# A change to a kernel

A Trainium2 kernel in Tile for eight cores. Each change is traced through the code before it is run; then its result is given, and at the end why.

## The inputs

From the reference program:

~~~python
D_MODEL = 2048
BATCH = 1
SEQ = 256
DEPTH = 1
CHUNK = 64
Q_BLOCK = 128
EPS = 1e-6
SB_HEADS = 4
HEAD_DIM = 128
SB_WIDTH = SB_HEADS * HEAD_DIM
FOX_HEADS = 4
FOX_WIDTH = FOX_HEADS * HEAD_DIM
SSM_HEAD_DIM = 64
SSM_HEADS = 16
SSM_INNER = SSM_HEADS * SSM_HEAD_DIM
SSM_GROUPS = 2
SSM_STATE = 128
CONV_WIDTH = 4
SSM_CONV_DIM = SSM_INNER + 2 * SSM_GROUPS * SSM_STATE
N_BRANCH = 3
IN_PROJ_SIZES = (SB_WIDTH, SB_WIDTH, SB_WIDTH,
                 FOX_WIDTH, FOX_WIDTH, FOX_WIDTH, FOX_HEADS,
                 SSM_INNER, SSM_CONV_DIM, SSM_HEADS,
                 N_BRANCH * D_MODEL)
IN_PROJ_WIDTH = sum(IN_PROJ_SIZES)
N_EXPERTS = 16
N_EXPERT_GROUPS = 4
EXPERTS_PER_GROUP = N_EXPERTS // N_EXPERT_GROUPS
TOPK_GROUPS = 1
TOP_K = 2
D_FF_EXPERT = 1024
kernel_name = 'hybrid_sb_fox_ssd_moe_encoder'
~~~

## The kernel

This version passes the check below. Parts that the changes do not touch are left out, as marked.

~~~python
import numpy as np
import concourse.bass as bass
import concourse.tile as tile
from concourse import mybir
F32 = mybir.dt.float32
BF = mybir.dt.bfloat16
AF = mybir.ActivationFunctionType
OP = mybir.AluOpType
AX = mybir.AxisListType
CORES = ("core_a", "core_b", "hbm")
GROUPS = [list(range(8))]
P = 128
T = 256
D = 2048
KT = 16
EPS = 1e-6
NEG = -1e30
CAP = 64
def input_shard_spec():
    return {
        "w_e_gate": (None, CORES, None, None),
        "w_e_up": (None, CORES, None, None),
# ... lines 23 to 35 left out
def _tables():
    i = np.arange(P)
    ident = np.eye(P, dtype=np.float32)
# ... lines 39 to 41 left out
    slots = np.tile(np.arange(T, dtype=np.float32)[None, :], (P, 1))
    pair = (np.arange(4)[None, :] < np.arange(4)[:, None]).astype(np.float32).reshape(1, 16)
    pair = np.tile(pair, (P, 1))
# ... lines 45 to 57 left out
KEEP = ("gates", "rows", "pay1a", "pay1s", "x2", "x2T", "hh", "hl")
NW = 11
NW2 = 3
DEPTH = 4
def kernel(tc, ins, outs):
    nc = tc.nc
    out_ap = outs[0]
    pid = nc.partition_id()
# ... lines 66 to 69 left out
    NSH = shared_np.shape[1]
    NPC = percore_np.shape[2]
    ctx = []
    def pool(name, bufs=1, **kw):
        cm = tc.tile_pool(name=name, bufs=bufs, **kw)
        p = cm.__enter__()
        ctx.append(cm)
        return p
    cst = pool("cst")
# ... lines 79 to 81 left out
    wts = pool("wts", bufs=NW)
    hcm = tc.tile_pool(name="hpool", bufs=1)
    hpool = hcm.__enter__()
# ... lines 85 to 87 left out
    def open_scratch(name, **kw):
        cm = tc.tile_pool(name=name, bufs=1, **kw)
        cur[0] = cm.__enter__()
        return cm
# ... lines 92 to 94 left out
    class _Wk:
        def tile(self, shape, dt, name, bufs=2):
            seen[name] = seen.get(name, 0) + 1
            return cur[0].tile(shape, dt, name=f"{name}_{seen[name]}", tag=name, bufs=bufs)
    wk = _Wk()
    cnt = [0]
    def sb(shape, dt=F32, name=None, p=None, tag=None):
        cnt[0] += 1
        n = f"{name or 't'}_{cnt[0]}"
        if p is None:
            p = act if (name in KEEP or (tag or "").startswith("R")) else cur[0]
        return p.tile(shape, dt, name=n, tag=tag or n)
    def ps(shape=(P, 512), dt=F32, name="ps"):
        cnt[0] += 1
        return psp.tile(list(shape), dt, name=f"{name}_{cnt[0]}", tag="bank")
    def psbig(name):
        cnt[0] += 1
        return psb.tile([P, 512], F32, name=f"{name}_{cnt[0]}", tag="big")
    wcnt = [0]
    def wslot(name, p=None):
        cnt[0] += 1
        wcnt[0] += 1
        return (p or wts).tile([P, 4096], BF, name=f"{name}_{cnt[0]}", tag="w")
    mm = nc.tensor.matmul
    V = nc.vector
    S = nc.scalar
    G = nc.gpsimd
    TT = V.tensor_tensor
    TS = V.tensor_scalar
    STT = V.scalar_tensor_tensor
    def split(hi, lo, src):
        S.copy(hi, src)
        TT(lo, src, hi, OP.subtract)
    def sigm(dst, src):
        TS(dst, src, -1.0, 40.0, OP.mult, OP.min)
        S.activation(dst, dst, AF.Exp)
        S.activation(dst, dst, AF.Ln, bias=1.0)
        S.activation(dst, dst, AF.Exp, scale=-1.0)
    loads = []
    def after(inst, prev, why):
        tc.add_manual_dep(
            inst.ins, prev.ins.name,
            mybir.DependencyInfo(mybir.DependencyClass.Sync, mybir.DependencyReason.DATA), reason=why,
        )
    def behind(inst, prev):
        tc.add_manual_dep(
            inst.ins, prev.ins.name,
            mybir.DependencyInfo(mybir.DependencyClass.NoSync, mybir.DependencyReason.DATA), reason="issue order",
        )
    def wload(dst, src, gate=None):
        inst = nc.sync.dma_start(out=dst, in_=src)
        if len(loads) >= DEPTH:
            after(inst, loads[-DEPTH], "pace")
        if gate is not None:
            after(inst, gate, "exchange first")
        loads.append(inst)
        return inst
    def load2(wv, src, n=4, gate=None):
        m = wv.shape[1] // n
        for i in range(n):
            wload(wv[:, i * m : (i + 1) * m], src[:, i * m : (i + 1) * m], gate)
            gate = None
# ... lines 157 to 161 left out
    def load_ada(j, w=None):
        w = w or wslot("ada")
        load2(w[:].rearrange("p (k c) -> p k c", k=KT), w_ada_v[:, :, bass.ds(pid * 256 + j * D, 256)])
        ada_w[j] = w
    x_b = sb([P, 2, D], BF, "x_b")
# ... lines 167 to 179 left out
    prm_b = sb([P, 32], BF, "prm_b", cst)
# ... lines 181 to 184 left out
    onesb = sb([P, P], BF, "onesb", cst)
# ... lines 186 to 188 left out
    ident = shr[:, 0:128]
# ... lines 190 to 193 left out
    iota = shr[:, 512:768]
    pairm = shr[:, 768:784]
    identb = sb([P, P], BF, "identb", cst)
    V.tensor_copy(identb[:], shb_[:, 0:128])
    upsb = sb([P, P], BF, "upsb", cst)
# ... lines 199 to 201 left out
    goff = pid // 4 * 128
    def wcols(dst, off, n, gate=None):
        return wload(dst, w_in_v[:, :, bass.ds(off, n)], gate)
    w_qk = wslot("w_qk")
# ... lines 206 to 222 left out
    mod = sb([P, 6, 2], F32, "mod", cst)
    mt = [sb([P, 4], F32, f"mt{j}", cst) for j in range(6)]
    def ada(j):
        wv = ada_w[j][:].rearrange("p (k c) -> p k c", k=KT)
        mp = ps(name="mp")
        for ct in range(2):
            for k in range(KT):
                mm(mp[:, 2 * ct : 2 * ct + 2], lhsT=wv[:, k, ct * 128 : ct * 128 + 128], rhs=cond[:, k, :], start=(k == 0), stop=(k == KT - 1))
        V.tensor_copy(mt[j][:], mp[:, 0:4])
        mtv = mt[j][:].rearrange("p (c s) -> p c s", s=2)
        TT(mod[:, j, :], mtv[:, :, 0], mtv[:, :, 1], OP.add)
        TT(mod[:, j, :], mod[:, j, :], bada_b[:, j, :], OP.add)
    am = sb([P, 4], F32, "am", cst)
    ssx = sb([P, 2], F32, "ssx", cst)
    for t in range(2):
        junk = wk.tile([P, D], BF, name="junk", bufs=1)
# ... lines 239 to 243 left out
    def row_bc(dst, cols):
        for i, cl in enumerate(cols):
            dg = wk.tile([P, P], F32, name="diag")
            TS(dg[:], ident, cl, None, OP.mult)
            mm(dst[:, i * 128 : (i + 1) * 128], lhsT=ones, rhs=dg[:], start=True, stop=True)
# ... lines 249 to 257 left out
    def xn_pair(k2):
        cnt[0] += 1
        xt = psb.tile([P, 2, T], BF, name=f"xt_{cnt[0]}", tag="big")
        for i in range(2):
            k = 2 * k2 + i
            for t in range(2):
                nc.tensor.transpose(xt[:, i, t * 128 : (t + 1) * 128], x_b[:, t, k * 128 : (k + 1) * 128], identb[:])
        TT(xn[:, 2 * k2 : 2 * k2 + 2, :], xt[:], rrow[:], OP.mult)
# ... lines 266 to 273 left out
    with tc.collective(replica_groups=GROUPS, shared_outs=[mcol[:]], sems=1) as cc:
        n = cc.remote_dma_broadcast_einops(mcol[:], am[:], remote_sem=cc.sems[0], repeat="R p f -> S p R f")
        cc.wait_inc(cc.sems[0], n, acquire=[mcol[:]])
    pcr_b = sb([P, NPC], BF, "pcr_b", hpool)
    smalls = []
    class _Late:
        def dma_start(self, out, in_):
            smalls.append((out, in_))
    def flush(n):
        for _ in range(min(n, len(smalls))):
            o_, i_ = smalls.pop(0)
            nc.sync.dma_start(out=o_, in_=i_)
# ... lines 286 to 300 left out
    wcols(qkv_[:, :, 128:256], qoff + 512, 128, amr)
    cw = ins["conv_w"][0]
    for ti, off in enumerate((pid * 128, goff + 1024, goff + 1280)):
        g.dma_start(out=prm_b[:, 2 + ti * 5 : 6 + ti * 5], in_=cw[:, bass.ds(off, 128)].rearrange("w p -> p w"))
        g.dma_start(out=prm_b[:, 6 + ti * 5 : 7 + ti * 5], in_=col(ins["conv_b"][0][bass.ds(off, 128)]))
    g.dma_start(out=prm_b[:, 17:18], in_=col(ins["g_ssm_norm"][0]))
    for h in range(2):
        g.dma_start(out=prm_b[h * 64 : (h + 1) * 64, 18:19], in_=ins["d_skip"][0:1, h : h + 1].partition_broadcast(64))
    g.dma_start(out=prm_b[:, 24:26], in_=ins["g_norm_ffn"][0].rearrange("(k p) -> p k", p=P))
    br_b = sb([P, 16], BF, "br_b", cst)
    g.dma_start(out=br_b[:], in_=ins["b_router"][:].partition_broadcast(P))
    wr_b = sb([P, 2, 16], BF, "wr_b", cst)
    g.dma_start(out=wr_b[:], in_=ins["w_router"][:, :].rearrange("(k p) e -> p k e", p=P))
    xs_b = sb([P, 2, 256], BF, "xs_b", cst)
    g.dma_start(out=xs_b[:], in_=ins["x"][0][:, bass.ds(pid * 256, 256)].rearrange("(t p) d -> p t d", p=P))
    wcols(w_v[:, :, 0:128], qoff + 1024, 128)
    flush(3)
    wcols(xbv_[:, :, 0:128], pid * 128 + 4100, 128)
    flush(3)
    wcols(xbv_[:, :, 128:256], goff + 5124, 128)
    flush(3)
    wcols(czv_[:, :, 0:128], goff + 5380, 128)
    flush(3)
    wcols(czv_[:, :, 128:256], pid * 128 + 3076, 128)
    flush(3)
    ada_s = [wslot("ada") for _ in range(3)]
    w_g = []
    for b in range(3):
        w = wslot("w_g")
        load2(w[:].rearrange("p (k c) -> p k c", k=KT), w_in_v[:, :, bass.ds(pid * 256 + 5652 + b * D, 256)])
        flush(3)
        w_g.append(w)
    hh = sb([P, KT, T], BF, "hh", hpool, tag="hh")
    hl = sb([P, KT, T], BF, "hl", hpool, tag="hl")
    for k in range(KT):
        r, j = k // 2, k % 2
        hf = wk.tile([P, T], F32, name="hf", bufs=4)
# ... lines 338 to 345 left out
    prm = sb([P, 32], F32, "prm", cst)
    br = sb([P, 16], F32, "br", cst)
    wr = sb([P, 2, 16], F32, "wr", cst)
    def cols_units(pt, c0, wv, w0, n):
        for k in range(KT):
            for ci in range(n):
                for hi, hx in enumerate((hh, hl)):
                    mm(
                        pt[:, c0 + ci * 256 : c0 + ci * 256 + 256], lhsT=wv[:, k, w0 + ci * 128 : w0 + ci * 128 + 128], rhs=hx[:, k, :],
                        start=(k == 0 and hi == 0 and ci == 0 and c0 == 0), stop=(k == KT - 1 and hi == 1), skip_group_check=True,
                    )
            yield n / 2
    def v_units(pv):
        for k in range(KT):
            for t in range(2):
                for hi, hx in enumerate((hh, hl)):
                    mm(
                        pv[:, t * 131 : t * 131 + 131], lhsT=hx[:, k, t * 128 : t * 128 + 128], rhs=w_v[:, k, 0:131],
                        start=(k == 0 and hi == 0 and t == 0), stop=(k == KT - 1 and hi == 1), skip_group_check=True,
                    )
            yield 0.6
    chains = []
    def pump(gen):
        for w in gen:
            for ch in chains:
                ch[1] -= w
                while ch[0] is not None and ch[1] <= 0:
                    with tc.high_priority():
                        try:
                            ch[1] += next(ch[0])
                        except StopIteration:
                            ch[0] = None
    def drain():
        while any(ch[0] is not None for ch in chains):
            for ch in chains:
                if ch[0] is not None:
                    try:
                        next(ch[0])
                    except StopIteration:
                        ch[0] = None
    pay1a = sb([P, 512], BF, "pay1a", act, tag="pay1a")
    pay1sf = sb([P, 258], F32, "pay1s", act, tag="pay1s")
    pay1s = pay1sf[:].bitcast(BF)
    rcv1a = sb([P, 8, 512], BF, "rcv1a", tag="R1a")
    rcv1sf = sb([P, 8, 258], F32, "rcv1s", tag="R1b")
    rcv1s = rcv1sf[:].bitcast(BF)
    vf = sb([P, 2, 131], F32, "vf")
    def att_chain(pqk, pv):
        sq = sb([P, 512], F32, "sq", tag="s1")
        S.activation(sq[:], pqk[:], AF.Square)
        q_k = sb([P, 512], F32, "q_k")
        V.tensor_copy(q_k[:], pqk[:])
        behind(V.tensor_copy(pcr[:], pcr_b[:]), hl_last)
        behind(V.tensor_copy(prm[:, 0:2], prm_b[:, 0:2]), hl_last)
        behind(V.tensor_copy(prm[:, 19:24], prm_b[:, 19:24]), hl_last)
        gq = sb([P, 2], F32, "gq", cst)
        TS(gq[:], prm[:, 0:2], isfox, issb, OP.mult, OP.add)
        TS(gq[:, 0:1], gq[:, 0:1], float(128 ** -0.5), None, OP.mult)
        yield 3
        rp = ps(name="rp")
        mm(rp[:], lhsT=ones, rhs=sq[:], start=True, stop=True)
        rq = sb([P, 512], F32, "rq", tag="s2")
        TS(rq[:], rp[:], 1.0 / 128, EPS, OP.mult, OP.add)
        S.activation(rq[:], rq[:], AF.Ln)
        S.activation(rq[:], rq[:], AF.Exp, scale=-0.5)
        TS(rq[:], rq[:], isfox, issb, OP.mult, OP.add)
        for i in range(2):
            STT(q_k[:, i * 256 : i * 256 + 256], q_k[:, i * 256 : i * 256 + 256], gq[:, i : i + 1], rq[:, i * 256 : i * 256 + 256], OP.mult, OP.mult)
        yield 8
        V.tensor_copy(vf[:].rearrange("p t f -> p (t f)"), pv[:, 0:262])
        fcol = sb([P, 2], F32, "fcol", cst)
        for t in range(2):
            TS(fcol[:, t : t + 1], vf[:, t, 128:129], prm[:, 23:24], isfox, OP.add, OP.mult)
        fb = sb([P, 384], F32, "fb")
        yield 3
        fp = ps(name="fp")
        row_bc(fp, [fcol[:, 0:1], fcol[:, 1:2]])
        S.mul(fb[:, 0:128], fp[:, 1:129], -1.0)
        S.mul(fb[:, 128:383], fp[:, 1:256], -1.0)
        V.memset(fb[:, 383:384], 0.0)
        yield 4
        zp = ps(name="zp")
        mm(zp[:, 0:128], lhsT=q_k[:, 0:128], rhs=q_k[:, 256:384], start=True, stop=True)
        mm(zp[:, 128:384], lhsT=q_k[:, 128:256], rhs=q_k[:, 256:512], start=True, stop=True)
        zf = sb([P, 384], F32, "zf")
# ... lines 431 to 433 left out
        ab = sb([P, 384], F32, "ab", tag="s2")
# ... lines 435 to 470 left out
        with tc.collective(replica_groups=GROUPS, shared_outs=[rcv1a[:]], sems=1) as cc:
            n = cc.remote_dma_broadcast_einops(rcv1a[:], pay1a[:], remote_sem=cc.sems[0], repeat="R p f -> S p R f")
            cc.wait_inc(cc.sems[0], n, acquire=[rcv1a[:]])
    xa = sb([P, 4, T], F32, "xa")
    def ssm_chain(pxb, pcc, pcz):
# ... lines 476 to 512 left out
        V.memset(cv[:, :, 0:3], 0.0)
        S.copy(cv[:, 1, 3:259], pxb[:, 256:512])
        S.copy(cv[:, 0, 3:259], pxb[:, 0:256])
        sg = sb([P, 4, T], F32, "sg")
        def conv(ti, en):
            b0 = 2 + ti * 5
            en.tensor_scalar(xa[:, ti, :], cv[:, ti, 3:259], prm[:, b0 + 3 : b0 + 4], prm[:, b0 + 4 : b0 + 5], OP.mult, OP.add)
            for w in range(3):
                en.scalar_tensor_tensor(xa[:, ti, :], cv[:, ti, w : w + 256], prm[:, b0 + w : b0 + w + 1], xa[:, ti, :], OP.mult, OP.add)
            sigm(sg[:, ti], xa[:, ti])
            TT(xa[:, ti], xa[:, ti], sg[:, ti], OP.mult)
        V.tensor_copy(prm[:, 2:19], prm_b[:, 2:19])
        V.tensor_copy(prm[:, 24:26], prm_b[:, 24:26])
        conv(1, V)
        conv(0, V)
        yield 9
        S.copy(cv[:, 2, 3:259], pcc[:, 0:256])
        conv(2, V)
        yield 10
        gp = ps(name="gp")
        mm(gp[:, 0:256], lhsT=xa[:, 1, 0:128], rhs=xa[:, 2, :], start=True, stop=True)
        mm(gp[:, 256:384], lhsT=xa[:, 1, 128:256], rhs=xa[:, 2, 128:256], start=True, stop=True)
        gm = sb([P, 384], F32, "gm")
        TT(gm[:, 0:128], gp[:, 0:128], upi, OP.mult)
# ... lines 537 to 568 left out
        with tc.collective(replica_groups=GROUPS, shared_outs=[rcv1sf[:]], sems=1) as cc:
            n = cc.remote_dma_broadcast_einops(rcv1sf[:], pay1sf[:], remote_sem=cc.sems[0], repeat="R p f -> S p R f")
            cc.wait_inc(cc.sems[0], n, acquire=[rcv1sf[:]])
    ew = {}
    eplan = [(w, e, q) for e in range(2) for w in ("w_e_gate", "w_e_up") for q in range(4)]
    eplan += [("w_e_down", e, q) for q in range(4) for e in range(2)]
    enext = [0]
    def eload(n, p=None, gate=None, slot=None):
        for _ in range(n):
            w, e, q = eplan[enext[0]]
            enext[0] += 1
            s = slot if slot is not None else wslot("we", p)
            if w == "w_e_down":
                v = s[:].rearrange("p (f d) -> p f d", f=8)
                src = ins[w][0, e].rearrange("(f p) d -> p f d", p=P)[:, :, q * 512 : q * 512 + 512]
            else:
                v = s[:].rearrange("p (k f) -> p k f", k=KT)
                src = ins[w][0, e].rearrange("(k p) f -> p k f", p=P)[:, :, q * 256 : q * 256 + 256]
            load2(v, src, gate=gate)
            ew[w, e, q] = v
    gates = sb([P, 3, 2, T], F32, "gates", act, tag="gates")
    def gate_units(b, ci):
        pg = psbig("pg")
        yield from cols_units(pg, 0, w_g[b][:].rearrange("p (k c) -> p k c", k=KT), ci * 128, 1)
        sigm(gates[:, b, ci, :], pg[:, 0:256])
    pqk, pv, pxb, pcc, pcz = (psbig(n) for n in ("pqk", "pv", "pxb", "pcc", "pcz"))
    flush(99)
    load_ada(2, ada_s[0])
    load_ada(4, ada_s[1])
    load_ada(3, ada_s[2])
    load_ada(5)
    w_br = wslot("w_br")
    wbr = w_br[:].rearrange("p (k c) -> p k c", k=KT)
    wload(wbr[:, 0:4, :], ins["w_branch_sb"][0].rearrange("(k p) c -> p k c", p=P))
    wload(wbr[:, 4:8, :], ins["w_branch_fox"][0].rearrange("(k p) c -> p k c", p=P))
    wload(wbr[:, 8:16, :], ins["w_branch_ssm"][0].rearrange("(k p) c -> p k c", p=P))
    pump(cols_units(pqk, 0, qkv_, 0, 2))
    w_o = wslot("w_o")
    wov = w_o[:].rearrange("p (k c) -> p k c", k=KT)
    load2(wov, ins["w_out"][0].rearrange("(k p) c -> p k c", p=P))
# ... lines 609 to 614 left out
    pump(cols_units(pcz, 0, czv_, 128, 1))
    eload(1)
    for ci in range(2):
        pump(gate_units(0, ci))
    ada(2)
    ada(4)
    eload(2)
    pump(gate_units(1, 0))
    ada(3)
    eload(2)
    pump(gate_units(1, 1))
    eload(1)
    V.tensor_copy(br[:], br_b[:])
    V.tensor_copy(wr[:], wr_b[:])
    drain()
    mid.__exit__(None, None, None)
    cur[0] = pool("late", reuse_waits="tile")
    wts2 = pool("wts2", bufs=NW2, reuse_waits="tile")
    eload(NW2, wts2)
    ssum = sb([P, 2], F32, "ssum", cst)
    mg = sb([P, 2, T], F32, "mg", tag="mg")
    pay2 = sb([P, 2, 2, T], BF, "pay2")
    rcv2 = [sb([P, 8, 512], BF, "rcv2", tag=f"R2{c}") for c in "ab"]
    def branch_mm(bp, c0, kk0, kk1, ci, first):
        for kk in range(kk0, kk1):
            for hi in range(2):
                if kk < 8:
                    rhs = rcv1a[:, kk, hi * 256 : hi * 256 + 256]
                else:
                    rhs = rcv1s[:, kk - 8, hi * 256 : hi * 256 + 256]
                mm(
                    bp[:, c0 : c0 + 256], lhsT=wbr[:, kk, ci * 128 : ci * 128 + 128], rhs=rhs,
                    start=(first and kk == kk0 and hi == 0), stop=(kk == kk1 - 1 and hi == 1), skip_group_check=True,
                )
    def ssm_norm_row():
        V.tensor_reduce(ssum[:], rcv1sf[:, :, 256:258].rearrange("p r t -> p t r"), AX.X, OP.add)
        TS(ssum[:], ssum[:], 1.0 / 1024, EPS, OP.mult, OP.add)
        S.activation(ssum[:], ssum[:], AF.Ln)
        S.activation(ssum[:], ssum[:], AF.Exp, scale=-0.5)
        sdg = sb([P, 2, P], F32, "sdg")
        for t in range(2):
            TS(sdg[:, t, :], ident, ssum[:, t : t + 1], None, OP.mult)
        srp = ps(name="srp")
        for t in range(2):
            mm(srp[:, t * 128 : t * 128 + 128], lhsT=ones, rhs=sdg[:, t, :], start=True, stop=True)
        srow = sb([P, T], F32, "srow")
        S.copy(srow[:], srp[:, 0:T])
        return srow
    def branch_a(ci):
        bp = psbig("bp")
        branch_mm(bp, 0, 0, 4, ci, True)
        branch_mm(bp, 256, 4, 8, ci, False)
        TT(mg[:, ci, :], gates[:, 0, ci, :], bp[:, 0:256], OP.mult)
        TT(gates[:, 1, ci, :], gates[:, 1, ci, :], bp[:, 256:512], OP.mult)
        TT(mg[:, ci, :], mg[:, ci, :], gates[:, 1, ci, :], OP.add)
    def branch_b(ci):
        bp2 = psbig("bp2")
        branch_mm(bp2, 0, 8, 16, ci, True)
        TT(gates[:, 2, ci, :], gates[:, 2, ci, :], srow[:], OP.mult)
        TT(gates[:, 2, ci, :], gates[:, 2, ci, :], bp2[:, 0:256], OP.mult)
        TT(mg[:, ci, :], mg[:, ci, :], gates[:, 2, ci, :], OP.add)
        split(pay2[:, ci, 0, :], pay2[:, ci, 1, :], mg[:, ci, :])
    pump(gate_units(2, 0))
    with tc.high_priority():
        srow = ssm_norm_row()
    branch_a(0)
    branch_b(0)
    pump(gate_units(2, 1))
    eload(1)
    eload(1, slot=sb([P, 4096], BF, "we_hh", hpool, tag="hh"))
    eload(1, slot=sb([P, 4096], BF, "we_hl", hpool, tag="hl"))
    branch_a(1)
    branch_b(1)
    with tc.collective(replica_groups=GROUPS, shared_outs=[rcv2[0][:], rcv2[1][:]], sems=2) as cc:
        ns = []
        for ci in range(2):
            ns.append(cc.remote_dma_broadcast_einops(
                rcv2[ci][:], pay2[:, ci].rearrange("p s t -> p (s t)"), remote_sem=cc.sems[ci], repeat="R p f -> S p R f"
            ))
        for ci in range(2):
            cc.wait_inc(cc.sems[ci], ns[ci], acquire=[rcv2[ci][:]])
    x2T = sb([P, 2, T], F32, "x2T")
    xsq = sb([P, 2, T], F32, "xsq", tag="mg")
# ... lines 698 to 701 left out
    wra = sb([P, 2, 16], F32, "wra", cst)
    rows = sb([P, 256], F32, "rows")
    xT = sb([P, 2, T], F32, "xT", cst)
    def misc():
        ada(5)
        STT(af[:], mod[:, 4, :], 1.0, prm[:, 24:26], OP.add, OP.mult)
        for ci in range(2):
            TS(wra[:, ci, :], wr[:, ci, :], af[:, ci : ci + 1], None, OP.mult)
        xtp = ps((P, 512), BF, name="xtp")
        for ci in range(2):
            for t in range(2):
                nc.tensor.transpose(xtp[:, ci * 256 + t * 128 : ci * 256 + t * 128 + 128], xs_b[:, t, ci * 128 : ci * 128 + 128], identb[:])
        S.copy(xT[:].rearrange("p c t -> p (c t)"), xtp[:])
        shb = sb([P, 2, P], F32, "shb")
        for ci in range(2):
            TS(shb[:, ci, :], ones, mod[:, 3, ci : ci + 1], None, OP.mult)
        lpc = ps(name="lpc")
        for ci in range(2):
            mm(lpc[:, 0:16], lhsT=shb[:, ci, :], rhs=wr[:, ci, :], start=(ci == 0), stop=(ci == 1))
        V.tensor_copy(pay3f[:, 34:50], lpc[:, 0:16])
        V.tensor_copy(pay3f[:, 50:52], mod[:, 3, :])
        rb = ps(name="rb")
        row_bc(rb, [mod[:, 5, 0:1], mod[:, 5, 1:2]])
        S.copy(rows[:], rb[:, 0:256])
    for ci in range(2):
        if ci == 1:
            misc()
        for di in range(2):
            for r in range(8):
                for hi in range(2):
# ... lines 732 to 734 left out
                    )
    eload(3)
    for c in "ab":
        eload(1, slot=sb([P, 4096], BF, "we_r2", act, tag=f"R2{c}"))
    lp = ps(name="lp")
    for di in range(2):
# ... lines 741 to 758 left out
    rcv3 = sb([P, 8, 512], BF, "rcv3b", tag="R1a")
    with tc.collective(replica_groups=GROUPS, shared_outs=[rcv3f[:], rcv3[:]], sems=2) as cc:
        n0 = cc.remote_dma_broadcast_einops(rcv3f[:], pay3f[:], remote_sem=cc.sems[0], repeat="R p f -> S p R f")
        n1 = cc.remote_dma_broadcast_einops(
            rcv3[:], pay3b[:].rearrange("p t c -> p (t c)"), remote_sem=cc.sems[1], repeat="R p f -> S p R f"
        )
        cc.wait_inc(cc.sems[0], n0, acquire=[rcv3f[:]])
        cc.wait_inc(cc.sems[1], n1, acquire=[rcv3[:]])
    x2 = sb([P, 2, 256], F32, "x2")
    xtk = ps((P, 2, 256), F32, name="xtk")
    for t in range(2):
        for di in range(2):
            nc.tensor.transpose(xtk[:, t, di * 128 : di * 128 + 128], x2T[:, di, t * 128 : t * 128 + 128], ident)
    S.copy(x2[:], xtk[:])
    lsum = sb([P, 50], F32, "lsum", cst)
    V.tensor_reduce(lsum[:], rcv3f[:, :, 0:50].rearrange("p r f -> p f r"), AX.X, OP.add)
    rst = sb([P, 2], F32, "rst", cst)
    TS(rst[:], lsum[:, 32:34], 1.0 / D, EPS, OP.mult, OP.add)
    S.activation(rst[:], rst[:], AF.Ln)
    S.activation(rst[:], rst[:], AF.Exp, scale=-0.5)
    lg = sb([P, 2, 16], F32, "lg", cst)
    for t in range(2):
        STT(lg[:, t, :], lsum[:, t * 16 : t * 16 + 16], rst[:, t : t + 1], lsum[:, 34:50], OP.mult, OP.add)
    aff = sb([P, 2, 16], F32, "aff", cst)
    TS(aff[:], lg[:], -1.0, 80.0, OP.mult, OP.min)
    aex = S.activation(aff[:], aff[:], AF.Exp)
    TS(aff[:], aff[:], 1.0, None, OP.add)
    V.reciprocal(aff[:], aff[:])
# ... lines 787 to 791 left out
    for t in range(2):
        TT(sel[:, t, :], aff[:, t, :], br[:], OP.add)
    def rank4(dst, s, n):
        a = s.unsqueeze(2).broadcast_to([P, n, 4, 4])
        b = s.unsqueeze(3).broadcast_to([P, n, 4, 4])
        m = pairm.rearrange("p (i j) -> p i j", i=4).unsqueeze(1).broadcast_to([P, n, 4, 4])
        g1 = sb([P, n, 4, 4], F32, "g1", cst)
        g2 = sb([P, n, 4, 4], F32, "g2", cst)
        TT(g1[:], a, b, OP.is_gt)
        TT(g2[:], a, b, OP.is_equal)
        TT(g2[:], g2[:], m, OP.mult)
        TT(g1[:], g1[:], g2[:], OP.add)
        V.tensor_reduce(dst, g1[:], AX.X, OP.add)
# ... lines 805 to 818 left out
    cho = st3[:, 0]
# ... lines 820 to 826 left out
    own = sb([P, 3, 2, 2], F32, "own", cst)
    V.tensor_copy(own[:, 0], cho[:, :, bass.ds(pid * 2, 2)])
    V.tensor_copy(own[:, 2].rearrange("p t e -> p (t e)"), pp[:, 0:4])
    wse = st3[:, 1]
    TT(wse, aff[:], cho, OP.mult)
    wsum = sb([P, 2], F32, "wsum", cst)
    V.tensor_reduce(wsum[:], wse, AX.X, OP.add)
    V.reciprocal(wsum[:], wsum[:])
    for t in range(2):
        TS(wse[:, t, :], wse[:, t, :], wsum[:, t : t + 1], None, OP.mult)
    V.tensor_copy(own[:, 1], wse[:, :, bass.ds(pid * 2, 2)])
    shf = sb([P, 8, 2], F32, "shf", cst)
    V.tensor_copy(shf[:], rcv3f[:, :, 50:52])
    shfk = shf[:].rearrange("p r c -> p (r c)")
    part = sb([P, 8, 2, 256], BF, "part", tag="R2a")
    def moe_pass(pi):
        gw = sb([P, 2, 2, CAP], BF, "gw")
        ww = sb([P, 2, 2, CAP], BF, "ww")
        for e in range(2):
            for t in range(2):
                sl = iota[:, pi * CAP : (pi + 1) * CAP]
                TS(gw[:, t, e, :], sl, own[:, 2, t, e : e + 1], own[:, 0, t, e : e + 1], OP.is_equal, OP.mult)
        for e in range(2):
            for t in range(2):
                TS(ww[:, t, e, :], gw[:, t, e, :], own[:, 1, t, e : e + 1], None, OP.mult)
        hg = sb([P, KT, P], BF, "hg", hpool, tag="wv")
        for k4 in range(4):
            hp = ps(name="hp")
            for kk in range(4):
                k = k4 * 4 + kk
                for t in range(2):
                    mm(
                        hp[:, kk * 128 : kk * 128 + 128], lhsT=h2[:, t, k // 2, (k % 2) * 128 : (k % 2) * 128 + 128],
                        rhs=gw[:, t].rearrange("p e s -> p (e s)"), start=(t == 0), stop=(t == 1),
                    )
            if k4 % 2:
                for kk in range(4):
                    k = k4 * 4 + kk
                    S.activation(hg[:, k, :], hp[:, kk * 128 : kk * 128 + 128], AF.Identity, bias=shfk[:, k : k + 1])
            else:
                TT(
                    hg[:, k4 * 4 : k4 * 4 + 4, :], hp[:].rearrange("p (k s) -> p k s", k=4),
                    shfk[:, k4 * 4 : k4 * 4 + 4].unsqueeze(2).broadcast_to([P, 4, P]), OP.add,
                )
        sw = sb([P, T], BF, "sw")
        swp = ps((P, T), BF, name="swp")
        for t in range(2):
            nc.tensor.transpose(swp[:, t * 128 : t * 128 + 128], ww[:, t].rearrange("p e s -> p (e s)"), identb[:])
        V.tensor_copy(sw[:], swp[:])
        scr = sb([P, 3, 512], F32, "scr", act, tag="gates")
        actT = scr[:, 0].bitcast(BF).rearrange("p (f s) -> p f s", f=8)
        gsb, sgb = scr[:, 1], scr[:, 2]
        for e in range(2):
            es = slice(e * CAP, e * CAP + CAP)
            prods = []
            for which in ("w_e_gate", "w_e_up"):
                gpz = psbig("gpz")
                for fq in range(4):
                    wv = ew[which, e, fq]
                    for f2 in range(2):
                        fi = fq * 2 + f2
                        for k in range(KT):
                            mm(
                                gpz[:, fi * 64 : fi * 64 + 64], lhsT=wv[:, k, f2 * 128 : f2 * 128 + 128], rhs=hg[:, k, es],
                                start=(k == 0), stop=(k == KT - 1),
                            )
                    if enext[0] < len(eplan):
                        eload(1)
                prods.append(gpz)
            V.tensor_copy(gsb, prods[0][:])
            sigm(sgb, gsb)
            TT(gsb, gsb, sgb, OP.mult)
            TT(actT[:, :, es], gsb.rearrange("p (f s) -> p f s", f=8), prods[1][:].rearrange("p (f s) -> p f s", f=8), OP.mult)
        y = sb([P, D], BF, "y", act, tag="R1a")
        for q4 in range(4):
            yp2 = ps(name="yp2")
            for f in range(8):
                for e in range(2):
                    es = slice(e * CAP, e * CAP + CAP)
                    mm(yp2[es, :], lhsT=actT[:, f, es], rhs=ew["w_e_down", e, q4][:, f, :], start=(f == 0), stop=(f == 7))
            S.copy(y[:, q4 * 512 : q4 * 512 + 512], yp2[:])
        for t in range(2):
            for q4 in range(4):
                cp2 = ps(name="cp2")
                mm(cp2[:], lhsT=sw[:, t * 128 : t * 128 + 128], rhs=y[:, q4 * 512 : q4 * 512 + 512], start=True, stop=True)
                dst = part[:, q4 * 2 : q4 * 2 + 2, t, :]
                src = cp2[:].rearrange("p (r c) -> p r c", r=2)
                if pi == 0:
                    (V.tensor_copy if q4 % 2 else S.copy)(dst, src)
                else:
                    TT(dst, dst, src, OP.add)
    moe_pass(0)
    rcv4 = sb([P, 8, 512], BF, "rcv4", tag="R2b")
    with tc.collective(replica_groups=GROUPS, shared_outs=[rcv4[:]], sems=1) as cc:
        n = cc.remote_dma_broadcast_einops(
            rcv4[:], part[:].rearrange("p r t c -> p r (t c)"), remote_sem=cc.sems[0], rearrange="R p S f -> S p R f"
        )
        cc.wait_inc(cc.sems[0], n, acquire=[rcv4[:]])
    fps = ps(name="fps")
    for r in range(8):
        mm(fps[:], lhsT=identb[:], rhs=rcv4[:, r, :], start=(r == 0), stop=(r == 7))
    fo = sb([P, 2, 256], F32, "fo")
    fob = sb([P, 2, 256], BF, "fob")
    for t in range(2):
        TT(fo[:, t, :], fps[:, t * 256 : t * 256 + 256], rows[:], OP.mult)
        TT(fob[:, t, :], fo[:, t, :], x2[:, t, :], OP.add)
    rcv5 = sb([P, 8, 512], BF, "rcv5", tag="R1a")
    with tc.collective(replica_groups=GROUPS, shared_outs=[rcv5[:]], sems=1) as cc:
        n = cc.remote_dma_broadcast_einops(
            rcv5[:], fob[:].rearrange("p t c -> p (t c)"), remote_sem=cc.sems[0], repeat="R p f -> S p R f"
        )
        cc.wait_inc(cc.sems[0], n, acquire=[rcv5[:]])
    r5 = rcv5[:].rearrange("p r (t c) -> p r t c", t=2)
    for t in range(2):
        (nc.sync if t else nc.scalar).dma_start(
            out=out_ap[0, t * 128 : t * 128 + 128, :].rearrange("p (r c) -> p r c", r=8), in_=r5[:, :, t, :]
        )
    order.__exit__(None, None, None)
    for cm in reversed(ctx):
        cm.__exit__(None, None, None)
~~~

## The check

Each version is built for the chip and then run in the instruction-level simulator with its race detector on. The run must end, and the outputs must be finite and agree with the reference within bounds. A version can fail by a data race, a semaphore race, a deadlock, NaN or inf, wrong values, a read of memory that it has not written, or a refusal by the build. The simulator fills memory that was never written with NaN and refuses most reads of bytes that still belong to an earlier tile. Tile gives a tile its slot at its first write; tiles of one tag take their slots in the order in which the code first writes them, while other ready work may be reordered; a deadlock over slots is found when the kernel is built.

## Change 1, to the kernel above

~~~diff
--- before.py
+++ after.py
@@ -107,6 +107,10 @@
     def ps(shape=(P, 512), dt=F32, name="ps"):
         cnt[0] += 1
         return psp.tile(list(shape), dt, name=f"{name}_{cnt[0]}", tag="bank")
+    def warm(n):
+        wp = ps(name="wp")
+        for _ in range(n):
+            mm(wp[:], lhsT=identb[:], rhs=rcv1a[:, 0, :], start=True, stop=True)
     def psbig(name):
         cnt[0] += 1
         return psb.tile([P, 512], F32, name=f"{name}_{cnt[0]}", tag="big")
@@ -126,10 +130,11 @@
         S.copy(hi, src)
         TT(lo, src, hi, OP.subtract)
     def sigm(dst, src):
-        TS(dst, src, -1.0, 40.0, OP.mult, OP.min)
-        S.activation(dst, dst, AF.Exp)
+        first = TS(dst, src, -1.0, 40.0, OP.mult, OP.min)
+        second = S.activation(dst, dst, AF.Exp)
         S.activation(dst, dst, AF.Ln, bias=1.0)
         S.activation(dst, dst, AF.Exp, scale=-1.0)
+        return first, second
     loads = []
     def after(inst, prev, why):
         tc.add_manual_dep(
@@ -312,7 +317,7 @@
     wr_b = sb([P, 2, 16], BF, "wr_b", cst)
     g.dma_start(out=wr_b[:], in_=ins["w_router"][:, :].rearrange("(k p) e -> p k e", p=P))
     xs_b = sb([P, 2, 256], BF, "xs_b", cst)
-    g.dma_start(out=xs_b[:], in_=ins["x"][0][:, bass.ds(pid * 256, 256)].rearrange("(t p) d -> p t d", p=P))
+    G.tensor_copy(xs_b[:], x_b[:, :, bass.ds(pid * 256, 256)])
     wcols(w_v[:, :, 0:128], qoff + 1024, 128)
     flush(3)
     wcols(xbv_[:, :, 0:128], pid * 128 + 4100, 128)
@@ -390,6 +395,7 @@
     rcv1sf = sb([P, 8, 258], F32, "rcv1s", tag="R1b")
     rcv1s = rcv1sf[:].bitcast(BF)
     vf = sb([P, 2, 131], F32, "vf")
+    vf_i = []
     def att_chain(pqk, pv):
         sq = sb([P, 512], F32, "sq", tag="s1")
         S.activation(sq[:], pqk[:], AF.Square)
@@ -412,7 +418,7 @@
         for i in range(2):
             STT(q_k[:, i * 256 : i * 256 + 256], q_k[:, i * 256 : i * 256 + 256], gq[:, i : i + 1], rq[:, i * 256 : i * 256 + 256], OP.mult, OP.mult)
         yield 8
-        V.tensor_copy(vf[:].rearrange("p t f -> p (t f)"), pv[:, 0:262])
+        vf_i.append(V.tensor_copy(vf[:].rearrange("p t f -> p (t f)"), pv[:, 0:262]))
         fcol = sb([P, 2], F32, "fcol", cst)
         for t in range(2):
             TS(fcol[:, t : t + 1], vf[:, t, 128:129], prm[:, 23:24], isfox, OP.add, OP.mult)
@@ -521,8 +527,8 @@
                 en.scalar_tensor_tensor(xa[:, ti, :], cv[:, ti, w : w + 256], prm[:, b0 + w : b0 + w + 1], xa[:, ti, :], OP.mult, OP.add)
             sigm(sg[:, ti], xa[:, ti])
             TT(xa[:, ti], xa[:, ti], sg[:, ti], OP.mult)
-        V.tensor_copy(prm[:, 2:19], prm_b[:, 2:19])
-        V.tensor_copy(prm[:, 24:26], prm_b[:, 24:26])
+        behind(V.tensor_copy(prm[:, 2:19], prm_b[:, 2:19]), vf_i[0])
+        behind(V.tensor_copy(prm[:, 24:26], prm_b[:, 24:26]), vf_i[0])
         conv(1, V)
         conv(0, V)
         yield 9
@@ -587,10 +593,11 @@
             load2(v, src, gate=gate)
             ew[w, e, q] = v
     gates = sb([P, 3, 2, T], F32, "gates", act, tag="gates")
+    sg_i = {}
     def gate_units(b, ci):
         pg = psbig("pg")
         yield from cols_units(pg, 0, w_g[b][:].rearrange("p (k c) -> p k c", k=KT), ci * 128, 1)
-        sigm(gates[:, b, ci, :], pg[:, 0:256])
+        sg_i[b, ci] = sigm(gates[:, b, ci, :], pg[:, 0:256])
     pqk, pv, pxb, pcc, pcz = (psbig(n) for n in ("pqk", "pv", "pxb", "pcc", "pcz"))
     flush(99)
     load_ada(2, ada_s[0])
@@ -624,8 +631,8 @@
     eload(2)
     pump(gate_units(1, 1))
     eload(1)
-    V.tensor_copy(br[:], br_b[:])
-    V.tensor_copy(wr[:], wr_b[:])
+    behind(V.tensor_copy(br[:], br_b[:]), vf_i[0])
+    behind(V.tensor_copy(wr[:], wr_b[:]), vf_i[0])
     drain()
     mid.__exit__(None, None, None)
     cur[0] = pool("late", reuse_waits="tile")
@@ -646,14 +653,16 @@
                     bp[:, c0 : c0 + 256], lhsT=wbr[:, kk, ci * 128 : ci * 128 + 128], rhs=rhs,
                     start=(first and kk == kk0 and hi == 0), stop=(kk == kk1 - 1 and hi == 1), skip_group_check=True,
                 )
-    def ssm_norm_row():
+    sdg = sb([P, 2, P], F32, "sdg", tag="sdg")
+    def ssm_norm_cols():
         V.tensor_reduce(ssum[:], rcv1sf[:, :, 256:258].rearrange("p r t -> p t r"), AX.X, OP.add)
         TS(ssum[:], ssum[:], 1.0 / 1024, EPS, OP.mult, OP.add)
         S.activation(ssum[:], ssum[:], AF.Ln)
-        S.activation(ssum[:], ssum[:], AF.Exp, scale=-0.5)
-        sdg = sb([P, 2, P], F32, "sdg")
-        for t in range(2):
-            TS(sdg[:, t, :], ident, ssum[:, t : t + 1], None, OP.mult)
+        e_ = S.activation(ssum[:], ssum[:], AF.Exp, scale=-0.5)
+        for t in range(2):
+            d_ = TS(sdg[:, t, :], ident, ssum[:, t : t + 1], None, OP.mult)
+        return d_, e_
+    def ssm_norm_row():
         srp = ps(name="srp")
         for t in range(2):
             mm(srp[:, t * 128 : t * 128 + 128], lhsT=ones, rhs=sdg[:, t, :], start=True, stop=True)
@@ -674,9 +683,11 @@
         TT(gates[:, 2, ci, :], gates[:, 2, ci, :], bp2[:, 0:256], OP.mult)
         TT(mg[:, ci, :], mg[:, ci, :], gates[:, 2, ci, :], OP.add)
         split(pay2[:, ci, 0, :], pay2[:, ci, 1, :], mg[:, ci, :])
+    nd, ne = ssm_norm_cols()
     pump(gate_units(2, 0))
-    with tc.high_priority():
-        srow = ssm_norm_row()
+    behind(sg_i[2, 0][0], nd)
+    behind(sg_i[2, 0][1], ne)
+    srow = ssm_norm_row()
     branch_a(0)
     branch_b(0)
     pump(gate_units(2, 1))
@@ -712,7 +723,7 @@
             for t in range(2):
                 nc.tensor.transpose(xtp[:, ci * 256 + t * 128 : ci * 256 + t * 128 + 128], xs_b[:, t, ci * 128 : ci * 128 + 128], identb[:])
         S.copy(xT[:].rearrange("p c t -> p (c t)"), xtp[:])
-        shb = sb([P, 2, P], F32, "shb")
+        shb = sb([P, 2, P], F32, "shb", tag="sdg")
         for ci in range(2):
             TS(shb[:, ci, :], ones, mod[:, 3, ci : ci + 1], None, OP.mult)
         lpc = ps(name="lpc")
@@ -720,9 +731,6 @@
             mm(lpc[:, 0:16], lhsT=shb[:, ci, :], rhs=wr[:, ci, :], start=(ci == 0), stop=(ci == 1))
         V.tensor_copy(pay3f[:, 34:50], lpc[:, 0:16])
         V.tensor_copy(pay3f[:, 50:52], mod[:, 3, :])
-        rb = ps(name="rb")
-        row_bc(rb, [mod[:, 5, 0:1], mod[:, 5, 1:2]])
-        S.copy(rows[:], rb[:, 0:256])
     for ci in range(2):
         if ci == 1:
             misc()
@@ -770,6 +778,10 @@
         for di in range(2):
             nc.tensor.transpose(xtk[:, t, di * 128 : di * 128 + 128], x2T[:, di, t * 128 : t * 128 + 128], ident)
     S.copy(x2[:], xtk[:])
+    rb = ps(name="rb")
+    row_bc(rb, [mod[:, 5, 0:1], mod[:, 5, 1:2]])
+    S.copy(rows[:], rb[:, 0:256])
+    warm(20)
     lsum = sb([P, 50], F32, "lsum", cst)
     V.tensor_reduce(lsum[:], rcv3f[:, :, 0:50].rearrange("p r f -> p f r"), AX.X, OP.add)
     rst = sb([P, 2], F32, "rst", cst)
@@ -838,18 +850,39 @@
     shf = sb([P, 8, 2], F32, "shf", cst)
     V.tensor_copy(shf[:], rcv3f[:, :, 50:52])
     shfk = shf[:].rearrange("p r c -> p (r c)")
-    part = sb([P, 8, 2, 256], BF, "part", tag="R2a")
-    def moe_pass(pi):
-        gw = sb([P, 2, 2, CAP], BF, "gw")
-        ww = sb([P, 2, 2, CAP], BF, "ww")
-        for e in range(2):
-            for t in range(2):
-                sl = iota[:, pi * CAP : (pi + 1) * CAP]
+    cha = sb([P, 2, 16], BF, "cha", cst)
+    V.tensor_copy(cha[:], cho)
+    pa = ps(name="pa")
+    pos = sb([P, 3, 16], F32, "pos", cst)
+    def all_positions():
+        mm(pa[:, 0:16], lhsT=upsb[:], rhs=cha[:, 0, :], start=True, stop=True)
+        mm(pa[:, 16:32], lhsT=onesb[:], rhs=cha[:, 0, :], start=True, stop=False)
+        mm(pa[:, 16:32], lhsT=upsb[:], rhs=cha[:, 1, :], start=False, stop=True)
+        mm(pa[:, 32:48], lhsT=onesb[:], rhs=cha[:, 0, :], start=True, stop=False)
+        mm(pa[:, 32:48], lhsT=onesb[:], rhs=cha[:, 1, :], start=False, stop=True)
+        S.copy(pos[:].rearrange("p a e -> p (a e)"), pa[:, 0:48])
+    def combine_rows(pi, ww):
+        for t in range(2):
+            for r in range(8):
+                for e in range(2):
+                    x = 2 * r + e
+                    G.tensor_scalar(
+                        ww[:, t, r, e * CAP : e * CAP + CAP], iota[:, pi * CAP : (pi + 1) * CAP],
+                        pos[:, t, x : x + 1], wse[:, t, x : x + 1], OP.is_equal, OP.mult,
+                    )
+    def combine_cols(dst, ww):
+        for r4 in range(2):
+            tp_ = ps((P, 4, 256), BF, name="ctp")
+            for r in range(4):
+                for t in range(2):
+                    nc.tensor.transpose(tp_[:, r, t * 128 : t * 128 + 128], ww[:, t, r4 * 4 + r, :], identb[:])
+            S.copy(dst[:, r4 * 4 : r4 * 4 + 4, :], tp_[:])
+    def gather(pi, hg):
+        gw = sb([P, 2, 2, CAP], BF, "gw", tag="gw")
+        sl = iota[:, pi * CAP : (pi + 1) * CAP]
+        for t in range(2):
+            for e in range(2):
                 TS(gw[:, t, e, :], sl, own[:, 2, t, e : e + 1], own[:, 0, t, e : e + 1], OP.is_equal, OP.mult)
-        for e in range(2):
-            for t in range(2):
-                TS(ww[:, t, e, :], gw[:, t, e, :], own[:, 1, t, e : e + 1], None, OP.mult)
-        hg = sb([P, KT, P], BF, "hg", hpool, tag="wv")
         for k4 in range(4):
             hp = ps(name="hp")
             for kk in range(4):
@@ -868,11 +901,7 @@
                     hg[:, k4 * 4 : k4 * 4 + 4, :], hp[:].rearrange("p (k s) -> p k s", k=4),
                     shfk[:, k4 * 4 : k4 * 4 + 4].unsqueeze(2).broadcast_to([P, 4, P]), OP.add,
                 )
-        sw = sb([P, T], BF, "sw")
-        swp = ps((P, T), BF, name="swp")
-        for t in range(2):
-            nc.tensor.transpose(swp[:, t * 128 : t * 128 + 128], ww[:, t].rearrange("p e s -> p (e s)"), identb[:])
-        V.tensor_copy(sw[:], swp[:])
+    def experts(hg, y, weight, between):
         scr = sb([P, 3, 512], F32, "scr", act, tag="gates")
         actT = scr[:, 0].bitcast(BF).rearrange("p (f s) -> p f s", f=8)
         gsb, sgb = scr[:, 1], scr[:, 2]
@@ -882,7 +911,7 @@
             for which in ("w_e_gate", "w_e_up"):
                 gpz = psbig("gpz")
                 for fq in range(4):
-                    wv = ew[which, e, fq]
+                    wv = weight(which, e, fq)
                     for f2 in range(2):
                         fi = fq * 2 + f2
                         for k in range(KT):
@@ -890,56 +919,99 @@
                                 gpz[:, fi * 64 : fi * 64 + 64], lhsT=wv[:, k, f2 * 128 : f2 * 128 + 128], rhs=hg[:, k, es],
                                 start=(k == 0), stop=(k == KT - 1),
                             )
-                    if enext[0] < len(eplan):
-                        eload(1)
+                    between(which, e, fq)
                 prods.append(gpz)
-            V.tensor_copy(gsb, prods[0][:])
-            sigm(sgb, gsb)
-            TT(gsb, gsb, sgb, OP.mult)
+                if which == "w_e_gate":
+                    sigm(sgb, gpz[:])
+                    TT(gsb, gpz[:], sgb, OP.mult)
             TT(actT[:, :, es], gsb.rearrange("p (f s) -> p f s", f=8), prods[1][:].rearrange("p (f s) -> p f s", f=8), OP.mult)
-        y = sb([P, D], BF, "y", act, tag="R1a")
         for q4 in range(4):
             yp2 = ps(name="yp2")
+            ws = [weight("w_e_down", e, q4) for e in range(2)]
             for f in range(8):
                 for e in range(2):
                     es = slice(e * CAP, e * CAP + CAP)
-                    mm(yp2[es, :], lhsT=actT[:, f, es], rhs=ew["w_e_down", e, q4][:, f, :], start=(f == 0), stop=(f == 7))
-            S.copy(y[:, q4 * 512 : q4 * 512 + 512], yp2[:])
-        for t in range(2):
-            for q4 in range(4):
-                cp2 = ps(name="cp2")
-                mm(cp2[:], lhsT=sw[:, t * 128 : t * 128 + 128], rhs=y[:, q4 * 512 : q4 * 512 + 512], start=True, stop=True)
-                dst = part[:, q4 * 2 : q4 * 2 + 2, t, :]
-                src = cp2[:].rearrange("p (r c) -> p r c", r=2)
-                if pi == 0:
-                    (V.tensor_copy if q4 % 2 else S.copy)(dst, src)
-                else:
-                    TT(dst, dst, src, OP.add)
-    moe_pass(0)
-    rcv4 = sb([P, 8, 512], BF, "rcv4", tag="R2b")
-    with tc.collective(replica_groups=GROUPS, shared_outs=[rcv4[:]], sems=1) as cc:
-        n = cc.remote_dma_broadcast_einops(
-            rcv4[:], part[:].rearrange("p r t c -> p r (t c)"), remote_sem=cc.sems[0], rearrange="R p S f -> S p R f"
-        )
-        cc.wait_inc(cc.sems[0], n, acquire=[rcv4[:]])
-    fps = ps(name="fps")
-    for r in range(8):
-        mm(fps[:], lhsT=identb[:], rhs=rcv4[:, r, :], start=(r == 0), stop=(r == 7))
-    fo = sb([P, 2, 256], F32, "fo")
+                    mm(yp2[es, :], lhsT=actT[:, f, es], rhs=ws[e][:, f, :], start=(f == 0), stop=(f == 7))
+            (V.tensor_copy if q4 % 2 else S.copy)(y[:, q4 * 512 : q4 * 512 + 512], yp2[:])
+    def exchange(rcv4, y):
+        with tc.collective(replica_groups=GROUPS, shared_outs=[rcv4], sems=1) as cc:
+            n = cc.remote_dma_broadcast_einops(
+                rcv4, y.rearrange("p (r f) -> p r f", r=8), remote_sem=cc.sems[0], rearrange="R p S f -> S p R f"
+            )
+            cc.wait_inc(cc.sems[0], n, acquire=[rcv4])
+    def combine(t, sm, rcv4):
+        fps = psbig("fps")
+        for r in range(8):
+            mm(fps[:, 0:256], lhsT=sm[:, r, t * 128 : t * 128 + 128], rhs=rcv4[:, r, :], start=(r == 0), stop=(r == 7))
+        return fps
+    hg = sb([P, KT, P], BF, "hg", hpool, tag="wv")
+    wwa = sb([P, 2, 8, P], BF, "wwa")
+    ys = sb([P, 2, D], BF, "ys", act, tag="R1a")
+    y, sall = ys[:, 0], ys[:, 1].rearrange("p (r t) -> p r t", r=8)
+    cnt_f = sb([P, 1], F32, "cntf", cst)
+    cnt_i = sb([P, 1], mybir.dt.int32, "cnti", cst)
+    def between(which, e, fq):
+        if enext[0] < len(eplan):
+            eload(1)
+        if (which, e, fq) == ("w_e_gate", 0, 0):
+            all_positions()
+            combine_rows(0, wwa)
+            V.tensor_reduce(cnt_f[:], pos[:, 2, :], AX.X, OP.max)
+            V.tensor_copy(cnt_i[:], cnt_f[:])
+        if (which, e, fq) == ("w_e_gate", 1, 3):
+            combine_cols(sall, wwa)
+    gather(0, hg)
+    experts(hg, y, lambda w, e, q: ew[w, e, q], between)
+    rcv4 = sb([P, 8, 256], BF, "rcv4", act, tag="R1b")
+    exchange(rcv4[:], y)
+    warm(8)
+    cmax = nc.values_load(cnt_i[0:1, 0:1], min_val=0, max_val=256)
+    def reload(w, e, q):
+        tl = wslot("wx")
+        if w == "w_e_down":
+            v = tl[:].rearrange("p (f d) -> p f d", f=8)
+            nc.sync.dma_start(out=v, in_=ins[w][0, e].rearrange("(f p) d -> p f d", p=P)[:, :, q * 512 : q * 512 + 512])
+        else:
+            v = tl[:].rearrange("p (k f) -> p k f", k=KT)
+            nc.sync.dma_start(out=v, in_=ins[w][0, e].rearrange("(k p) f -> p k f", p=P)[:, :, q * 256 : q * 256 + 256])
+        return v
+    def further(pi):
+        with tc.If(cmax > pi * CAP, preferred_fallthrough_block=False):
+            hgx = sb([P, KT, P], BF, "hgx", hpool, tag="wv")
+            gather(pi, hgx)
+            yx = wslot("yx")[:, 0:D]
+            experts(hgx, yx, reload, lambda *a: None)
+            wx = wslot("wwx")[:, 0 : 2 * 8 * P].rearrange("p (t r s) -> p t r s", t=2, r=8)
+            combine_rows(pi, wx)
+            sx = wslot("sx")[:, 0:D].rearrange("p (r t) -> p r t", r=8)
+            combine_cols(sx, wx)
+            rx = wslot("rx")[:, 0:D].rearrange("p (r c) -> p r c", r=8)
+            exchange(rx, yx)
+            tmp = sb([P, 256], F32, "tmpx", tag="tmpx")
+            for t in range(2):
+                fx = combine(t, sx, rx)
+                TT(tmp[:], fx[:, 0:256], rows[:], OP.mult)
+                TT(x2[:, t, :], x2[:, t, :], tmp[:], OP.add)
+            if pi < 3:
+                further(pi + 1)
+    further(1)
+    fo = sb([P, 2, 256], F32, "fo", tag="mg")
     fob = sb([P, 2, 256], BF, "fob")
+    rcv5 = [sb([P, 8, 256], BF, "rcv5", act, tag=f"R2{c}") for c in "ab"]
     for t in range(2):
-        TT(fo[:, t, :], fps[:, t * 256 : t * 256 + 256], rows[:], OP.mult)
+        fps = combine(t, sall, rcv4)
+        TT(fo[:, t, :], fps[:, 0:256], rows[:], OP.mult)
         TT(fob[:, t, :], fo[:, t, :], x2[:, t, :], OP.add)
-    rcv5 = sb([P, 8, 512], BF, "rcv5", tag="R1a")
-    with tc.collective(replica_groups=GROUPS, shared_outs=[rcv5[:]], sems=1) as cc:
-        n = cc.remote_dma_broadcast_einops(
-            rcv5[:], fob[:].rearrange("p t c -> p (t c)"), remote_sem=cc.sems[0], repeat="R p f -> S p R f"
-        )
-        cc.wait_inc(cc.sems[0], n, acquire=[rcv5[:]])
-    r5 = rcv5[:].rearrange("p r (t c) -> p r t c", t=2)
+    with tc.collective(replica_groups=GROUPS, shared_outs=[rcv5[0][:], rcv5[1][:]], sems=2) as cc:
+        ns = [
+            cc.remote_dma_broadcast_einops(rcv5[t][:], fob[:, t, :], remote_sem=cc.sems[t], repeat="R p f -> S p R f")
+            for t in range(2)
+        ]
+        for t in range(2):
+            cc.wait_inc(cc.sems[t], ns[t], acquire=[rcv5[t][:]])
     for t in range(2):
-        (nc.sync if t else nc.scalar).dma_start(
-            out=out_ap[0, t * 128 : t * 128 + 128, :].rearrange("p (r c) -> p r c", r=8), in_=r5[:, :, t, :]
+        nc.sync.dma_start(
+            out=out_ap[0, t * 128 : t * 128 + 128, :].rearrange("p (r c) -> p r c", r=8), in_=rcv5[t][:]
         )
     order.__exit__(None, None, None)
     for cm in reversed(ctx):
~~~

### Trace

1. The hunks in order.
- `warm(n)` is new: it takes a `psp` tile of tag "bank" and runs n matmuls that read `identb` and `rcv1a[:, 0, :]`.
- `sigm` returns two instructions.
- `xs_b` is filled by `G.tensor_copy` from `x_b` instead of a DMA.
- `vf_i` holds the `vf` copy; `prm`, `br` and `wr` copies get `behind(..., vf_i[0])`.
- `sg_i` holds the gate instructions.
- `ssm_norm_row` is split; `sdg` gets tag "sdg", shared with `shb`.
- `rb` and `rows` move to after the `xtk` copy, followed by `warm(20)`.
- `moe_pass` is replaced by `gather`, `experts`, `exchange`, `combine`, `combine_rows`, `combine_cols` and `all_positions`. `ys` takes tag "R1a", `rcv4` takes "R1b", `fps` moves to tag "big". `warm(8)` follows the exchange.
- `further(1..3)` are nested `tc.If` blocks on `cmax`, reusing "w" and "wv" slots.
- `rcv5` is split into two tiles on tags R2a and R2b with two semaphores.

2. `xs_b`. The old load took columns `pid*256 .. +256` of x, arranged `(t p) d -> p t d`. The new source `x_b[:, :, bass.ds(pid * 256, 256)]` is [128, 2, 256] of the [P, 2, D] bf16 tile, and `x_b[:, t, k*128...]` in `xn_pair` confirms the layout. Both operands are SBUF, which GpSimd may use. The reader is the transpose in `misc`, much later. This closes.

3. `vf_i[0]` is indexed inside `ssm_chain`, before `conv(1, V)`. Is the list filled by then? `att_chain` appends after its second yield. The pumps and `chains` entries that start each chain are among the left-out lines (609 to 614), so Python order there cannot be read. For `br` and `wr` the index is used near the end of the pumps, after both gate passes of b = 0 and 1. The dependency itself points from an earlier Vector instruction to a later one, so it adds no cycle.

4. `behind(sg_i[2, 0][0], nd)`. `nd` is the last `sdg` write, on VectorE; it needs `rcv1sf`, whose collective is emitted before `drain()` ends. `sg_i[2, 0][0]` is the VectorE `TS` after the `pg` matmuls, traced later than `nd`. Does `nd` need anything from gate (2,0)? Its inputs are `ssum` and `ident`, so no. `ne` and the `Exp` are likewise both on ScalarE. No cycle.

5. Tag "sdg": `sdg` is [P,2,P] F32, last read by the `srp` matmuls. `shb` has the same shape and its first write is in `misc`, after those reads. With one slot this is a plain wait on earlier work.

6. `warm`. Its matmul reads `rcv1a`, a name bound once in the printed code: `rcv1a = sb([P, 8, 512], BF, "rcv1a", tag="R1a")`. The tag starts with "R", so the pool is `act`. Shapes are legal: lhsT [128,128] bf16, rhs [128,512] bf16, output one full bank. The bytes were written by the first att exchange. The open question is whether they still belong to `rcv1a` when `warm` runs.

7. Users of tag "R1a" in `act`, in first-write order: `rcv1a` (att collective), `rcv3` (`rcv3 = sb([P, 8, 512], BF, "rcv3b", tag="R1a")`), then `ys` (`act, tag="R1a"`). Before the change the last read of `rcv1a` was in `branch_mm` for kk < 8, inside `branch_a(1)`. After it, `warm(20)` and `warm(8)` both read `rcv1a`, and both are traced after the `rcv3` collective. A tile's release depends on all of its accessors, so `rcv1a` can be released only after the last matmul of `warm(8)`.

8. Can `warm(20)` run ahead of `rcv3`? It needs a "bank" tile behind `lp`, `xtk` and `rb`. `xtk` comes from `x2T`, and `rb` comes from `mod[:, 5]`; neither reads `rcv3` in the printed lines. Taken alone, `warm(20)` could run first and merely delay the collective.

9. Can `warm(8)` run ahead of `rcv3`? Its `wp` is a "bank" tile whose first write follows, in code order, four `hp` of `gather(0, hg)`, `pa` of `all_positions`, two `ctp`, and four `yp2` of `experts`. Tiles of one tag are first written in that order, so `wp` cannot jump them.
`pa` needs `cha`, from `cho`. The routing is computed from `lsum`, from `rcv3f`. The last `yp2` needs `actT`, from `gpz`, from `hg`, from `hp`, whose operands are `h2`, `gw` and `own`. `shf` is copied from `rcv3f`, received in the same `tc.collective` as `rcv3`: `shared_outs=[rcv3f[:], rcv3[:]]`.
So `yp2` waits for that collective, the collective needs a slot for `rcv3`, that slot waits for `rcv1a`, and `rcv1a` waits for `warm(8)`, whose `wp` waits behind `yp2`. The ring is closed.

10. Does the ring depend on the slot count of `act`, whose opening line is left out? The `pool` default is `bufs=1`, which gives the ring of step 9. With two slots `rcv3` would take the other one, and whether `ys` would then need the slot of `rcv1a` depends on the readers of `rcv3`. In that case the copies into `ys` would wait for `warm(8)`. PSUM has eight banks and the five "big" tiles `pqk, pv, pxb, pcc, pcz` are taken together, which leaves little room for `wp`. One slot is what the default states, and the finding rests on it.

11. The rest, briefly. `all_positions` fills columns 0:16, 16:32 and 32:48 of one bank one group after another; by the Trainium skill's PSUM page a `first_mm` clears bits, not data, and each group is finished before the next starts. `pos[:, 2]` holds full counts, the same on every core, so the collectives within `tc.If(cmax > pi * CAP)` are entered alike. `combine_rows` uses only SBUF operands on GpSimd. `ctp` is [P,4,256] bf16, 2 KiB, one bank. `sigm(sgb, gpz[:])` and `TT(gsb, gpz[:], sgb)` have one PSUM input each.

12. `combine`: `sm[:, r, tokens]` has slots of core r on partitions, `rcv4[:, r, :]` holds 256 columns from core r for the same slots, and the sum over eight r gives tokens by columns. `wse` is zero for unchosen experts because it was multiplied by `cho`, so stray positions add nothing. `rcv4` on R1b and `rcv5` on R2a and R2b follow the last printed readers of those slots.

13. Weighing. The arithmetic of the new expert path holds in the printed lines. The fault is the late read of `rcv1a` in `warm(8)`: `rcv3`, the second tile of tag "R1a", must be written before `warm(8)` can be reached, yet gets its slot only after it. That holds on every schedule and would be met when the kernel is built. Should the allocator instead let `rcv3` take the slot, the stale read would be refused, which is less likely. The forecast is a deadlock over slots.

Verdict before the run: it deadlocks (chance of passing: 8 in 100).

### Result

The version deadlocked.

~~~text
concourse.bass_interp.DeadlockException: Deadlock detected!
Tile rcv3b_175_1637 (needed by I-1638, InstRemoteDMABroadcastHostgenTriggerAnt from kernel.py::768) is waiting for a slot of tag 'R1a' of pool 'act' (bufs=1); all of that tag's slots are held by rcv1a_63_456.
Tile we_217_1838 (needed by I-1839, InstDMACopy from kernel.py::150) is waiting for a slot of tag 'w' of pool 'wts' (bufs=11); all of that tag's slots are held by we_105_792, we_108_896, we_123_1098, we_124_1103, we_128_1189, we_129_1194, we_131_1236, we_147_1398, we_166_1588, we_167_1593, we_168_1598.
If the tiles on a line above must be live at the same time, raise bufs= for their tag or give some of them another tag.
Core 0, ins I-1640, InstRemoteDMABroadcastHostgenTriggerAnt from kernel.py::769 deadlocked waiting for instruction I-1638, InstRemoteDMABroadcastHostgenTriggerAnt from kernel.py::768 to complete in instruction I-1640
Core 0, ins I-1641, InstRemoteDMABroadcastHostgenTriggerAnt from kernel.py::770 deadlocked waiting for instruction I-1638, InstRemoteDMABroadcastHostgenTriggerAnt from kernel.py::768 to complete in instruction I-1641
Core 0, ins I-1641, InstRemoteDMABroadcastHostgenTriggerAnt from kernel.py::770 deadlocked waiting for instruction I-1640, InstRemoteDMABroadcastHostgenTriggerAnt from kernel.py::769 to start in instruction I-1641
Core 0, ins I-1642, InstRemoteWaitInc from kernel.py::773 deadlocked waiting for instruction I-1640, InstRemoteDMABroadcastHostgenTriggerAnt from kernel.py::769 to complete in instruction I-1642
Core 0, ins I-1642, InstRemoteWaitInc from kernel.py::773 deadlocked waiting for instruction I-1638, InstRemoteDMABroadcastHostgenTriggerAnt from kernel.py::768 to start in instruction I-1642
Core 0, ins I-1642, InstRemoteWaitInc from kernel.py::773 deadlocked waiting for instruction I-1641, InstRemoteDMABroadcastHostgenTriggerAnt from kernel.py::770 to start in instruction I-1642
[cut]
~~~

## Trying a fix

Steps 7 and 9 found it: `rcv3b_175_1637` waits in tag 'R1a', bufs=1, for `rcv1a_63_456`, which `warm` reads late. The 'w' line follows: `we_217_1838` waits behind the stalled experts. `warm` needs an operand that outlives both calls; `xs_b`, 512 bf16 columns in `cst`, is one.

~~~diff
--- before.py
+++ after.py
@@ -111,5 +111,5 @@
         wp = ps(name="wp")
         for _ in range(n):
-            mm(wp[:], lhsT=identb[:], rhs=rcv1a[:, 0, :], start=True, stop=True)
+            mm(wp[:], lhsT=identb[:], rhs=xs_b[:].rearrange("p t d -> p (t d)"), start=True, stop=True)
     def psbig(name):
         cnt[0] += 1
~~~

With the patch the last printed reader of `rcv1a` is `branch_a(1)`, so `rcv3` and then `ys` can take the slot. `xs_b` is written long before both calls, shares its tag with nothing and costs no new space; its 2 x 256 columns fill the bank as before. The run stopped before the nested `tc.If` blocks and their exchanges could be checked, and a second fault there is the main risk. Chance of passing: 82 in 100.

The patched version deadlocked.

~~~text
concourse.bass_interp.DeadlockException: Deadlock detected!
Tile rcv4_232_2495 (needed by I-2496, InstRemoteDMABroadcastHostgenTriggerAnt from kernel.py::937) is waiting for a slot of tag 'R1b' of pool 'act' (bufs=1); all of that tag's slots are held by h2_184_1694.
If the tiles on a line above must be live at the same time, raise bufs= for their tag or give some of them another tag.
Core 0, ins I-2498, InstRemoteDMABroadcastHostgenTriggerAnt from kernel.py::938 deadlocked waiting for instruction I-2496, InstRemoteDMABroadcastHostgenTriggerAnt from kernel.py::937 to complete in instruction I-2498
Core 0, ins I-2499, InstRemoteWaitInc from kernel.py::941 deadlocked waiting for instruction I-2498, InstRemoteDMABroadcastHostgenTriggerAnt from kernel.py::938 to complete in instruction I-2499
[cut]
~~~

### A second try, on top of the first

The first fault is gone: 'R1a' is no longer in the message, and a fault it hid shows. `rcv4_232_2495` waits in tag 'R1b', bufs=1, held by `h2_184_1694`. `h2` is made in left-out lines, but its readers are printed: `gather` reads `h2[:, t, k // 2, ...]`, and the change calls `gather(pi, hgx)` in `further`, after `exchange(rcv4[:], y)`. So `h2` must outlive the exchange that wants its slot, and step 12 was wrong about R1b. `rcv4` is read until the last `combine`, also after `further`, so the two need separate bytes. Tag "hh" of `hpool` fits: its last tile `we_hh` is a weight of 4096 bf16 columns, read only by the first `experts`, and `rcv4` needs 8 x 256 = 2048. R2b would also do, but `rcv5` follows there. The message is cut after two instruction lines.

~~~diff
--- before.py
+++ after.py
@@ -963,5 +963,5 @@
     gather(0, hg)
     experts(hg, y, lambda w, e, q: ew[w, e, q], between)
-    rcv4 = sb([P, 8, 256], BF, "rcv4", act, tag="R1b")
+    rcv4 = sb([P, 8, 256], BF, "rcv4", hpool, tag="hh")
     exchange(rcv4[:], y)
     warm(8)
~~~

`we_hh` is released by matmuls that precede the exchange, so `rcv4` gets its slot, while `h2` keeps R1b through the nested blocks. No tile follows in "hh", and the pool does not grow, since 2048 columns fit under 4096. The nested blocks take their weights from `reload`, not from `ew`, so nothing returns to `we_hh`. What remains is the first full run of the collectives inside `tc.If`, where a race or a value fault could still show. Chance of passing: 80 in 100.

The patched version passed the check.

The pass confirms that both rings are gone and that the nested `tc.If` blocks with their exchanges are built without a deadlock; whether `cmax` exceeded 64 in the run, so that their bodies were executed, is not printed. The patched version was not run on a chip. It cures both faults and adds no dependency by hand: `warm` and `rcv4` keep their places and roles. The slot does make `rcv4` wait for the last read of `we_hh`, but that read belongs to the matmuls that `y`, which the exchange sends, needs anyway. `xs_b` now stays in use through `warm(8)`, at no cost in a tag of its own. R2b as a home for `rcv4` was not tried.

## Why change 1 failed

Two rings lay on two one-slot tags. Under both is the rule that a tile is released after all its accessors; under the first also the rule that the tiles of one tag are first written in code order.

For 'R1a', the last printed read of `rcv1a` before the change was in `branch_a(1)`, ahead of `rcv3`. The new calls of `warm` added reads behind it, though `wp` is never read.

For 'R1b', the old kernel called only `moe_pass(0)`, so its reads of `h2` came before `rcv4`, and `rcv4` lay on "R2b". The change both put `rcv4` on the slot of `h2` and added `further`. The exchange then waited for the `gather` calls in it, while those stand behind `cmax` and after the exchange in the code. The message names the holder of the slot but not what keeps these calls back; that part is inferred from two facts together: Tile schedules a `tc.If` block as one unit, whose instructions cannot be moved one by one ahead of the exchange, and the block holds a later exchange of its own, `exchange(rx, yx)`. The first ring hid this one.

On a chip. The build stops while the instructions are being ordered, so no program exists and nothing reaches a chip.

The trace in hindsight. The forecast of a deadlock over slots was right, and steps 7 and 9 decided it. Step 12 missed the second ring: it says that `rcv4` on R1b follows "the last printed readers of those slots", yet `gather(pi, hgx)` in `further` reads `h2` after the exchange. Which tile held R1b was in left-out lines, so the printed code alone could not settle it, but a late read of `h2` was in plain view.

Step 10 errs in a side remark: the five "big" tiles are not "taken together", because each gets its slot only at its first write. Its two-slot branch was a guess, since readers of `rcv3` are left out; the message prints bufs=1, so nothing rests on it. Step 9 lists `own` as an operand of `hp`, which it reaches only through `gw`, and its link from `cho` to `lsum` crosses left-out lines; the path through `shf` and `hg` suffices. Step 3 rests on the left-out start of the chains. The wait for a 'w' slot was not foreseen; it is absent from the second message, which fits a consequence of the first ring.

To carry over. When a change adds a late read of an old tile, or gives a new tile an old tag, list that tag's tiles and find the last reader of each, conditional blocks included. With one slot, no read of the earlier tile may have to wait for the later tile or for work that needs it. A read that is only late in the code, and depends on nothing of that kind, just delays the later tile. Even a dummy matmul with an unread result keeps the slot.
